# A change to a kernel

A Trainium2 kernel in Tile. Each change is traced through the code before it is run; then its result is given, and at the end why.

## The inputs

From the reference program:

~~~python
D_MODEL = 2048
BATCH = 1
SEQ = 256
DEPTH = 1
LRU_WIDTH = D_MODEL
LRU_BLOCKS = 16
LRU_BLOCK_DIM = LRU_WIDTH // LRU_BLOCKS
LRU_C = 8.0
CONV_WIDTH = 4
CONV_LEFT = 2
N_HEADS = 16
N_KV_HEADS = 4
HEAD_DIM = 128
GROUP = N_HEADS // N_KV_HEADS
ATTN_WIDTH = N_HEADS * HEAD_DIM
KV_WIDTH = N_KV_HEADS * HEAD_DIM
WINDOW = 128
BLOCK = 128
ROPE_THETA = 500000.0
ROT_DIM = HEAD_DIM // 4
NORM_EPS = 1e-6
IN_SPLITS = (LRU_WIDTH, LRU_WIDTH, ATTN_WIDTH, KV_WIDTH, KV_WIDTH, ATTN_WIDTH, D_MODEL, D_MODEL)
IN_WIDTH = sum(IN_SPLITS)
kernel_name = 'hybrid_rglru_swa_gqa_encoder_block'
_drawn_inputs = setup_inputs
def setup_inputs(seed: int = 0) -> dict:
    key = jax.random.key(seed)
    ks = jax.random.split(key, 16)
    def nrm(k, shape, fan_in):
        return jax.random.normal(k, shape, jnp.float32) * (fan_in ** -0.5)
    L = DEPTH
    x = jax.random.normal(ks[0], (BATCH, SEQ, D_MODEL), jnp.float32)
    norm_pre_w = 1.0 + 0.02 * jax.random.normal(ks[1], (L, D_MODEL), jnp.float32)
    w_in = nrm(ks[2], (L, D_MODEL, IN_WIDTH), D_MODEL)
    conv_w = nrm(ks[3], (L, CONV_WIDTH, LRU_WIDTH), CONV_WIDTH)
    conv_b = 0.01 * jax.random.normal(ks[4], (L, LRU_WIDTH), jnp.float32)
    lru_w_r = nrm(ks[5], (L, 2, LRU_BLOCKS, LRU_BLOCK_DIM, LRU_BLOCK_DIM), LRU_BLOCK_DIM)
    lru_b_r = 0.01 * jax.random.normal(ks[6], (L, 2, LRU_WIDTH), jnp.float32)
    lru_w_i = nrm(ks[7], (L, 2, LRU_BLOCKS, LRU_BLOCK_DIM, LRU_BLOCK_DIM), LRU_BLOCK_DIM)
    lru_b_i = 0.01 * jax.random.normal(ks[8], (L, 2, LRU_WIDTH), jnp.float32)
    a_c = jax.random.uniform(ks[9], (L, 2, LRU_WIDTH), jnp.float32, minval=0.9, maxval=0.999)
    sig = a_c ** (1.0 / LRU_C)
    lru_lambda = jnp.log(sig) - jnp.log1p(-sig)
    attn_sink = jax.random.normal(ks[10], (L, N_HEADS), jnp.float32)
    w_proj_a = nrm(ks[11], (L, LRU_WIDTH, D_MODEL), LRU_WIDTH)
    w_proj_b = nrm(ks[12], (L, ATTN_WIDTH, D_MODEL), ATTN_WIDTH)
    w_out = nrm(ks[13], (L, D_MODEL, D_MODEL), D_MODEL)
    norm_post_w = 1.0 + 0.02 * jax.random.normal(ks[14], (L, D_MODEL), jnp.float32)
    return {'x': x, 'norm_pre_w': norm_pre_w, 'w_in': w_in, 'conv_w': conv_w, 'conv_b': conv_b,
            'lru_w_r': lru_w_r, 'lru_b_r': lru_b_r, 'lru_w_i': lru_w_i, 'lru_b_i': lru_b_i,
            'lru_lambda': lru_lambda, 'attn_sink': attn_sink, 'w_proj_a': w_proj_a,
            'w_proj_b': w_proj_b, 'w_out': w_out, 'norm_post_w': norm_post_w}
def setup_inputs(seed=0):
    import zlib
    import numpy as np
    out = dict(_drawn_inputs(seed))
    spreads = {}
    factors = {'lru_b_r': 27.411, 'lru_b_i': 8.0, 'attn_sink': 8.0, 'norm_post_w': 11.267}
    for name, (base, spread) in spreads.items():
        noise = np.random.default_rng([zlib.crc32(name.encode()), seed]).standard_normal(out[name].shape)
        drawn = base * np.exp(spread * noise) if base else spread * noise
        out[name] = __import__('jax').numpy.asarray(drawn.astype(out[name].dtype))
    for name, factor in factors.items():
        out[name] = (out[name] * factor).astype(out[name].dtype)
    return out
~~~

## The kernel

This version passes the check below.

~~~python
import numpy as np
from contextlib import ExitStack
import concourse.bass as bass
import concourse.tile as tile
from concourse import mybir
F32 = mybir.dt.float32
F32R = mybir.dt.float32r
AF = mybir.ActivationFunctionType
ALU = mybir.AluOpType
PSUM = bass.MemoryType.PSUM
P = 128
D = 2048
S = 256
KT = D // P
HEADS = 16
KV = 4
ROT = 32
EPS = 1e-6
UNITS = 31
EARLY = 4
AHEAD = 4
DECAY = 12
SPIN = 10
G = 1
LRU0 = 12
HEAD0 = 5
FIRST = 8
ROWS = 10
U0, GL0, Q0, K0, V0, GA0, ML0, MA0 = 0, 2048, 4096, 6144, 6656, 7168, 9216, 11264
PV_NORM = 0
PV_CW = 16
PV_CB = PV_CW + 64
PV_BR = PV_CB + 16
PV_BI = PV_BR + 32
PV_LAM = PV_BI + 32
PV_SINK = PV_LAM + 32
PV_N = PV_SINK + 16
def load_plan():
    plan = []
    def quad(m, c):
        plan.extend(("quad", m, c, i) for i in range(4))
    def pair(m, c, n):
        plan.extend(("blk", m, c + (n + i) * P, 0) for i in range(2))
    quad("w_in", U0)
    for i in range(8):
        if i < EARLY:
            pair("w_in", ML0, 2 * i)
        pair("w_in", GL0, 2 * i)
        pair("w_in", GA0, 2 * i)
        if i < 6:
            pair("w_in", U0, 2 * i + 4)
    pair("w_in", K0, 0)
    pair("w_in", K0, 2)
    quad("w_in", V0)
    fill = []
    for i in range(8):
        if i >= EARLY:
            fill.append(("w_in", ML0, 2 * i))
        fill.append(("w_proj_a", 0, 2 * i))
    for i in range(4):
        pair("w_in", Q0, 4 * i)
        pair("w_in", Q0, 4 * i + 2)
        for f in fill[2 * i:2 * i + 2]:
            pair(*f)
    for f in fill[8:]:
        pair(*f)
    for i in range(AHEAD):
        pair("w_in", MA0, 2 * i)
    for i in range(8):
        pair("w_proj_b", 0, 2 * i)
        if i + AHEAD < 8:
            pair("w_in", MA0, 2 * (i + AHEAD))
    for c in range(4):
        quad("w_out", c * 512)
    return plan
def body(ctx, tc, x, xT, wall, wlru, pvec, npost, ident_d, mask_d, rope_d, out):
    nc = tc.nc
    const = ctx.enter_context(tc.tile_pool(name="const", bufs=1))
    units = ctx.enter_context(tc.tile_pool(name="units", bufs=UNITS))
    ring = ctx.enter_context(tc.tile_pool(name="ring", bufs=3))
    small = ctx.enter_context(tc.tile_pool(name="small", bufs=2))
    psum = ctx.enter_context(tc.tile_pool(name="psum", bufs=4, space=PSUM))
    ctx.enter_context(tc.manual_schedule())
    def unit(name, dt=F32, shape=(P, 4, S)):
        return units.tile(list(shape), dt, tag="u", name=name)
    def bank(name, shape=(P, 2, S)):
        return psum.tile(list(shape), F32, tag="bg", name=name, bufs=4)
    def banks(name, shape=(P, 2, 2, S)):
        return psum.tile(list(shape), F32, tag="mm", name=name, bufs=2)
    def half_unit(name, tag, dt=F32, bufs=2):
        return small.tile([P, 2, S], dt, tag=tag, name=name, bufs=bufs)
    def pair_unit(name):
        return unit(name, F32R, (P, 2, 2, S))
    def tiny(name, n=2):
        return small.tile([P, n], F32, tag="tiny", name=name, bufs=24)
    def parts_of(h, l, src, cast=nc.scalar.copy):
        cast(h, src)
        nc.vector.tensor_tensor(l, src, h.bitcast(F32), ALU.subtract)
    plan = load_plan()
    steps, due = [], {}
    now = [0]
    def at(hs, fn):
        assert hs >= now[0], (hs, now[0])
        due.setdefault(hs, []).append(fn)
    first = {}
    def early(hs, fn):
        first[hs] = fn
    def soon(fn, d=1):
        at(now[0] + d, fn)
    raws, parts = {}, {}
    def fetch(i):
        if i >= len(plan) or i in raws:
            return
        raws[i] = ring.tile([P, 2048], F32, tag="raw", name=f"raw{i}", bufs=3)
        nc.sync.dma_start(raws[i], wall[i])
    def split(q, c=0, w=1024, cast=nc.scalar.copy):
        i, h = q // 2, q % 2
        if i >= len(plan):
            return
        if c == 0:
            parts[q] = [ring.tile([P, 1024], F32R, tag=f"w{s}", name=f"w{s}{i}_{h}", bufs=5) for s in "hl"]
        wh, wl = parts[q]
        parts_of(wh[:, c:c + w], wl[:, c:c + w], raws[i][:, h * 1024 + c:h * 1024 + c + w], cast)
    def mm3(ps, wh, wl, xh, xl, start, stop):
        nc.tensor.matmul(ps, wh, xh, start=start, stop=False)
        nc.tensor.matmul(ps, wh, xl, start=False, stop=False)
        nc.tensor.matmul(ps, wl, xh, start=False, stop=stop)
    def add_pair(name, act, done, spare=False, wide=True):
        got = {}
        def half(j, h, wh, wl):
            if j == 0 and h == 0:
                if wide:
                    got["ps"] = banks(name)
                else:
                    got["ps"] = bank(name) if spare else banks(name, (P, 2, S))
            ps = got["ps"][:, j]
            for k in range(8 * h, 8 * h + 8):
                sl = slice((k % 8) * P, (k % 8 + 1) * P)
                a = act[k // 2][:, k % 2]
                if not wide:
                    mm3(ps, wh[:, sl], wl[:, sl], a[:, 0], a[:, 1], k == 0, k == KT - 1)
                    continue
                if k > 0:
                    nc.tensor.matmul(ps[:, 1], wl[:, sl], a[:, 0], start=False, stop=False)
                nc.tensor.matmul(ps, wh[:, sl], a, start=k == 0, stop=k == KT - 1)
                if k == 0:
                    nc.tensor.matmul(ps[:, 1], wl[:, sl], a[:, 0], start=False, stop=False)
            if j == 1 and h == 1:
                soon(lambda: done(total(got["ps"]) if wide else got["ps"]))
        for j in range(2):
            steps.append(("blk", lambda h, wh, wl, j=j: half(j, h, wh, wl)))
    def total(ps):
        t = half_unit("total", "lo", F32, 1)
        nc.scalar.copy(t, ps[:, :, 1])
        nc.vector.tensor_tensor(t, ps[:, :, 0], t, ALU.add)
        return t
    def add_rows(name, act, done, spare=False, last=False):
        got, held = [], []
        def products(t, g, h, wh, wl):
            ts = slice(t * P, (t + 1) * P)
            for j in range(2):
                k = 4 * g + 2 * h + j
                sl = slice(j * 512, (j + 1) * 512)
                a = act[k // 2][:, k % 2, :, ts]
                mm3(got[t], a[:, 0], a[:, 1], wh[:, sl], wl[:, sl], k == 0, k == KT - 1)
        def half(g, h, wh, wl):
            if g == 0 and h == 0:
                if spare:
                    got.extend(bank(f"{name}{t}", (P, 512)) for t in range(2))
                else:
                    ps = banks(name, (P, 2, 512))
                    got.extend(ps[:, t] for t in range(2))
            products(0, g, h, wh, wl)
            if last and g >= 2:
                held.append((1, g, h, wh, wl))
            else:
                products(1, g, h, wh, wl)
            if g == 3 and h == 1:
                if last:
                    done(0, got[0])
                    for a in held:
                        products(*a)
                    done(1, got[1])
                else:
                    soon(lambda: [done(t, got[t]) for t in range(2)])
        for g in range(4):
            steps.append(("quad", lambda h, wh, wl, g=g: half(g, h, wh, wl)))
    warm = const.tile([P, 1], F32, name="warm")
    eps = const.tile([P, 1], F32, name="eps")
    ones = const.tile([P, P], F32, name="ones")
    nc.gpsimd.memset(ones, 1.0)
    nc.gpsimd.memset(warm, 0.0)
    nc.gpsimd.memset(eps, EPS)
    nc.scalar.activation(warm, warm, AF.Sigmoid)
    spin = bank("spin", (P, 512))
    for _ in range(SPIN):
        nc.tensor.matmul(spin[:, 0:P], ones, ones, start=True, stop=True)
    pv = const.tile([P, PV_N], F32, name="pv")
    nc.scalar.dma_start(pv, pvec)
    norm = lambda k: pv[:, PV_NORM + k:PV_NORM + k + 1]
    ident = const.tile([P, P], F32, name="ident")
    mask = const.tile([P, 2, S], F32, name="mask")
    rope = const.tile([ROT, 2, S], F32, name="rope")
    rbc = const.tile([P, S], F32, name="rbc")
    xt = [unit(f"xT{i}") for i in range(4)]
    xs = []
    raws[0] = ring.tile([P, 2048], F32, tag="raw", name="raw0", bufs=3)
    for j in range(4):
        nc.sync.dma_start(xt[0][:, j], xT[0, :, j])
        nc.sync.dma_start(raws[0][:, j * 512:(j + 1) * 512], wall[0, :, j * 512:(j + 1) * 512])
    for i in (1, 2):
        for j in (0, 2):
            nc.sync.dma_start(xt[i][:, j:j + 2], xT[i, :, j:j + 2])
            if j == 0:
                raws[i] = ring.tile([P, 2048], F32, tag="raw", name=f"raw{i}", bufs=3)
            nc.sync.dma_start(raws[i][:, j * 512:(j + 2) * 512], wall[i, :, j * 512:(j + 2) * 512])
    nc.sync.dma_start(xt[3], xT[3])
    def scale_x(i, j):
        if j % 2 == 0:
            xs.append(pair_unit(f"xs{2 * i + j // 2}"))
        h, l = xs[-1][:, j % 2, 0], xs[-1][:, j % 2, 1]
        nc.scalar.activation(h, xt[i][:, j], AF.Copy, scale=norm(4 * i + j))
        nc.vector.scalar_tensor_tensor(l, xt[i][:, j], norm(4 * i + j), h.bitcast(F32), ALU.mult, ALU.subtract)
    for j in range(4):
        scale_x(0, j)
        split(j // 2, j % 2 * 512, 512, nc.vector.tensor_copy if j == 0 else nc.scalar.copy)
    for j in range(4):
        scale_x(1, j)
        if j % 2 == 1:
            split(2 + j // 2)
    sq = {}
    def square(i):
        sq[i] = unit(f"sq{i}")
        nc.scalar.activation(sq[i], xt[i], AF.Square)
    def sq_add(i):
        nc.vector.tensor_tensor(sq[0], sq[0], sq.pop(i), ALU.add)
    def row_sum():
        a = sq[0]
        nc.vector.tensor_tensor(a[:, 0:2], a[:, 0:2], a[:, 2:4], ALU.add)
        nc.vector.tensor_tensor(a[:, 0], a[:, 0], a[:, 1], ALU.add)
    def row_scale():
        rps = bank("rps")
        nc.tensor.matmul(rps[:, 0], ones, sq.pop(0)[:, 0], start=True, stop=True)
        nc.scalar.activation(rbc, rps[:, 0], AF.Sqrt, scale=1.0 / D, bias=eps)
        nc.vector.reciprocal(rbc, rbc)
    for j in range(4):
        at(j // 2, lambda j=j: scale_x(2, j))
    early(2, lambda: [scale_x(3, j) for j in range(4)])
    for i in range(4):
        at(i, lambda i=i: square(i))
    for i in range(1, 4):
        at(2 + i, lambda i=i: sq_add(i))
    at(6, row_sum)
    at(ROWS, row_scale)
    rtok = const.tile([P, 2], F32, name="rtok")
    def token_scale():
        for t in range(2):
            dg = small.tile([P, P], F32, tag="diag", name=f"diag{t}", bufs=1)
            nc.vector.tensor_tensor(dg, rbc[:, t * P:(t + 1) * P], ident, ALU.mult)
            nc.scalar.activation(dg, dg, AF.Copy, accum_out=rtok[:, t:t + 1])
    at(40, token_scale)
    def load_tables():
        nc.sync.dma_start(ident, ident_d)
        nc.sync.dma_start(mask, mask_d)
        nc.sync.dma_start(rope, rope_d)
    at(20, load_tables)
    ups = []
    def u_quad(g, h, wh, wl):
        if g == 0 and h == 0:
            ups.extend(banks(f"u_ps{b}") for b in range(2))
        for j in range(2):
            k = 4 * g + 2 * h + j
            a = xs[k // 2][:, k % 2]
            for n, (w, m) in enumerate(((wh, 0), (wh, 1), (wl, 0))):
                for b in range(4):
                    sl = slice(j * 512 + b * P, j * 512 + (b + 1) * P)
                    nc.tensor.matmul(ups[b // 2][:, b % 2, 0], w[:, sl], a[:, m], start=k == 0 and n == 0, stop=k == KT - 1 and n == 2)
    for g in range(4):
        steps.append(("quad", lambda h, wh, wl, g=g: u_quad(g, h, wh, wl)))
    upads = {}
    def upad_tile(n):
        t = small.tile([P, 2, S + 3], F32, tag="upad", name=f"upad{n}", bufs=2)
        nc.gpsimd.memset(t[:, :, 0:2], 0.0)
        nc.gpsimd.memset(t[:, :, S + 2:S + 3], 0.0)
        upads[n] = t
        return t
    def scaled(dst, ps):
        nc.vector.tensor_tensor(dst, ps, rbc.unsqueeze(1).to_broadcast([P, 2, S]), ALU.mult)
    def evac_quad(n):
        scaled(upad_tile(n)[:, :, 2:2 + S], ups[n // 2][:, :, 0])
    at(ROWS + 1, lambda: evac_quad(0))
    at(ROWS + 1, lambda: evac_quad(2))
    cpos = const.tile([P, 32], F32, name="cpos")
    cneg = const.tile([P, 32], F32, name="cneg")
    lam = pv[:, PV_LAM:PV_LAM + 32]
    ab, e, den, s2, pl, rl = (const.tile([P, 32], F32, name=f"sp_{n}") for n in ("ab", "e", "den", "s2", "pl", "rl"))
    horner = lambda n: lambda: nc.vector.scalar_tensor_tensor(pl, pl, 1.0 / n, s2, ALU.add, ALU.mult)
    for i, fn in enumerate([
        lambda: nc.vector.scalar_tensor_tensor(ab, lam, -1.0, lam, ALU.mult, ALU.max),
        lambda: nc.scalar.activation(e, ab, AF.Exp, scale=-1.0),
        lambda: nc.vector.tensor_scalar(den, e, 2.0, None, ALU.add),
        lambda: nc.vector.reciprocal(den, den),
        lambda: nc.vector.tensor_tensor(e, e, den, ALU.mult),
        lambda: nc.vector.tensor_tensor(s2, e, e, ALU.mult),
        lambda: nc.vector.tensor_scalar(pl, s2, 1.0 / 19, None, ALU.mult),
        *(horner(n) for n in (17, 15, 13, 11, 9, 7, 5, 3)),
        lambda: nc.vector.scalar_tensor_tensor(pl, pl, 1.0, e, ALU.add, ALU.mult),
        lambda: nc.vector.tensor_scalar(rl, lam, -8.0, 0.0, ALU.mult, ALU.max),
        lambda: nc.vector.scalar_tensor_tensor(cpos, pl, 16.0, rl, ALU.mult, ALU.add),
        lambda: nc.vector.tensor_scalar(cneg, cpos, -1.0, None, ALU.mult),
    ]):
        at(DECAY + i // 2, fn)
    sgl, sga = [], []
    ya, yb = [None] * 8, [None] * 8
    def lru_pair(n, b):
        v = {}
        def load():
            v["raw"] = unit(f"lraw{n}", F32, (P, 1024))
            nc.sync.dma_start(v["raw"], wlru[n // 2])
        def weights():
            v["wh"] = unit(f"lwh{n}", F32R, (P, 1024))
            v["wl"] = unit(f"lwl{n}", F32R, (P, 1024))
            parts_of(v["wh"], v["wl"], v.pop("raw"))
        def conv(j):
            if j == 0:
                v["u"] = half_unit(f"uu{n}", "uu")
            up = upads[n]
            u = v["u"][:, j]
            cw = pv[:, PV_CW + (n + j) * 4:PV_CW + (n + j) * 4 + 4]
            cb = pv[:, PV_CB + n + j:PV_CB + n + j + 1]
            nc.vector.tensor_scalar(u, up[:, j, 0:S], cw[:, 0:1], cb, ALU.mult, ALU.add)
            for tap in range(1, 4):
                nc.vector.scalar_tensor_tensor(u, up[:, j, tap:tap + S], cw[:, tap:tap + 1], u, ALU.mult, ALU.add)
            if j == 1:
                upads.pop(n)
        def u_parts():
            v["uh"] = half_unit(f"uh{n}", "ph", F32R, 1)
            v["ul"] = half_unit(f"ul{n}", "pl", F32R, 1)
            parts_of(v["uh"], v["ul"], v["u"])
        def gates(j):
            for d in range(2):
                ps = v["g", j, d] = bank(f"gate{n}_{j}{d}")
                for g in range(2):
                    c = j * 512 + (2 * g + d) * P
                    mm3(ps[:, g], v["wh"][:, c:c + P], v["wl"][:, c:c + P], v["uh"][:, j], v["ul"][:, j], True, True)
        def sigmoids(j):
            if j == 0:
                v["gr"] = unit(f"gr{n}")
                v["gi"] = unit(f"gi{n}")
            for d in range(2):
                ps = v.pop(("g", j, d))
                b = d * 16 + n + j
                nc.scalar.activation(v["gr"][:, 2 * d + j], ps[:, 0], AF.Sigmoid, bias=pv[:, PV_BR + b:PV_BR + b + 1])
                nc.scalar.activation(v["gi"][:, 2 * d + j], ps[:, 1], AF.Sigmoid, bias=pv[:, PV_BI + b:PV_BI + b + 1])
        def gated():
            for d in range(2):
                nc.vector.tensor_tensor(v["gi"][:, 2 * d:2 * d + 2], v["gi"][:, 2 * d:2 * d + 2], v["u"], ALU.mult)
        def decays(key, f, c, d):
            if d == 0:
                v[key] = unit(f"{key}{n}")
            for j in range(2):
                b = d * 16 + n + j
                nc.scalar.activation(v[key][:, 2 * d + j], v["gr"][:, 2 * d + j], f, scale=c[:, b:b + 1])
        def scale1():
            nc.vector.scalar_tensor_tensor(v["th"], v["gr"], 1.0, v["th"], ALU.add, ALU.mult)
        def scans():
            a, h, b = v["a"], v["gr"], v["gi"]
            for j in range(2):
                nc.vector.tensor_tensor_scan(h[:, j], a[:, j], b[:, j], 0.0, ALU.mult, ALU.add)
                nc.vector.tensor_tensor_scan(h[:, 2 + j, ::-1], a[:, 2 + j, ::-1], b[:, 2 + j, ::-1], 0.0, ALU.mult, ALU.add)
        def gate_out():
            h = v["gr"]
            y = sgl[n // 4][:, n % 4:n % 4 + 2]
            nc.vector.tensor_tensor(h[:, 0:2], h[:, 0:2], h[:, 2:4], ALU.add)
            nc.vector.tensor_tensor(y, h[:, 0:2], y, ALU.mult)
            v.clear()
        def y_parts():
            q = n // 2
            ya[q] = pair_unit(f"ya{q}")
            parts_of(ya[q][:, :, 0], ya[q][:, :, 1], sgl[n // 4][:, n % 4:n % 4 + 2])
        at(max(b - 4, 7), load)
        for d, fn in (
            (0, lambda: conv(0)), (1, lambda: conv(1)), (2, weights), (3, u_parts),
            (6, lambda: gates(0)), (7, lambda: gates(1)), (7, lambda: sigmoids(0)), (8, lambda: sigmoids(1)),
            (9, lambda: decays("th", AF.Tanh, cpos, 0)), (9, lambda: decays("th", AF.Tanh, cpos, 1)), (9, gated),
            (10, lambda: decays("a", AF.Exp, cneg, 0)), (11, lambda: decays("a", AF.Exp, cneg, 1)),
            (11, lambda: nc.scalar.activation(v["gr"], v["a"], AF.Square)), (12, scale1),
            (13, lambda: nc.scalar.activation(v["th"], v["th"], AF.Sqrt)),
            (16, lambda: nc.vector.tensor_tensor(v["gi"], v["gi"], v["th"], ALU.mult)),
            (17, scans), (19, gate_out),
        ):
            at(b + d + (G if d > 5 else 0), fn)
        at(b + 21 + G, y_parts)
    def silu_evac(units_list, n):
        def done(ps):
            if n % 4 == 0:
                units_list.append(unit(f"sg{n}"))
            dst = units_list[n // 4][:, n % 4:n % 4 + 2]
            sg = half_unit(f"sig{n}", "p")
            scaled(dst, ps)
            nc.scalar.activation(sg, dst, AF.Sigmoid)
            nc.vector.tensor_tensor(dst, dst, sg, ALU.mult)
        return done
    tm, sm, ms = [], [], []
    def gate_evac(units_list, n):
        def done(ps):
            if n % 4 == 0:
                units_list.append(unit(f"mg{n}"))
            t = units_list[n // 4][:, n % 4:n % 4 + 2]
            scaled(t, ps)
            nc.scalar.activation(t, t, AF.Sigmoid)
        return done
    add_ml = lambda i, spare=False: add_pair(f"ml{i}", xs, gate_evac(tm, 2 * i), spare, i >= EARLY)
    b = LRU0
    for c in range(8):
        if c < EARLY:
            add_ml(c, c == 0)
        add_pair(f"gl{2 * c}", xs, silu_evac(sgl, 2 * c), c == 0, c > 0)
        add_pair(f"ga{2 * c}", xs, silu_evac(sga, 2 * c), c == 0 and EARLY == 0)
        if c < 6:
            n = 2 * c + 4
            add_pair(f"u{n}", xs, lambda ps, n=n: scaled(upad_tile(n)[:, :, 2:2 + S], ps))
        lru_pair(2 * c, b)
        b += 16 if c < EARLY else 12
    swap = [(i + 16) % 32 for i in range(32)]
    def add_heads(name, then):
        v = {}
        def evac(n):
            def done(ps):
                v[n] = half_unit(f"{name}f{n}", "uu")
                scaled(v[n], ps)
                for d in range(4):
                    soon(lambda d=d: rotate(n, d), d + 1)
            return done
        def rotate(n, d):
            t = v[n]
            r = t[0:ROT]
            if d == 0:
                v["s"] = small.tile([ROT, 2, S], F32, tag="upad", name=f"{name}s{n}", bufs=2)
                nc.vector.stream_shuffle(v["s"], r, swap)
                nc.vector.tensor_tensor(r, r, rope[:, 0].unsqueeze(1).to_broadcast([ROT, 2, S]), ALU.mult)
            elif d == 1:
                s = v["s"]
                nc.vector.tensor_tensor(s, s, rope[:, 1].unsqueeze(1).to_broadcast([ROT, 2, S]), ALU.mult)
                nc.vector.tensor_tensor(r, r, s, ALU.add)
            elif d == 2:
                if n == 0:
                    v["h"], v["l"] = unit(f"{name}h", F32R), unit(f"{name}l", F32R)
                parts_of(v["h"][:, n:n + 2], v["l"][:, n:n + 2], t)
            elif n == 2:
                then(v["h"], v["l"])
                v.clear()
        for n in (0, 2):
            add_pair(f"{name}{n}", xs, evac(n))
    kv = {}
    add_heads("k", lambda h, l: kv.update(kh=h, kl=l))
    def v_evac(t, ps):
        if t == 0:
            kv["vh"], kv["vl"] = (unit(f"v{s}", F32R, (P, 2, 512)) for s in "hl")
        vh, vl = kv["vh"][:, t], kv["vl"][:, t]
        nc.scalar.activation(vh, ps, AF.Copy, scale=rtok[:, t:t + 1])
        nc.vector.scalar_tensor_tensor(vl, ps, rtok[:, t:t + 1], vh.bitcast(F32), ALU.mult, ALU.subtract)
    add_rows("v_ps", xs, v_evac)
    def head(hd, qh, ql, b):
        g, j = hd // 4, hd % 4
        sk = pv[:, PV_SINK + hd:PV_SINK + hd + 1]
        ts = [slice(t * P, (t + 1) * P) for t in range(2)]
        v = {}
        def scores():
            v["sc"] = bank(f"sc{hd}")
            for t in range(2):
                mm3(v["sc"][:, t], qh[:, j, ts[t]], ql[:, j, ts[t]], kv["kh"][:, g], kv["kl"][:, g], True, True)
        def expo():
            p = v["p"] = half_unit(f"p{hd}", "p")
            sc = v.pop("sc")
            m, nm, es = tiny(f"m{hd}"), tiny(f"nm{hd}"), tiny(f"es{hd}")
            dn = v["dn"] = tiny(f"dn{hd}")
            for t in range(2):
                nc.vector.tensor_tensor_reduce(p[:, t], sc[:, t], mask[:, t], P ** -0.5, sk, ALU.add, ALU.max, m[:, t:t + 1])
            nc.vector.tensor_scalar(nm, m, -1.0, None, ALU.mult)
            for t in range(2):
                nc.scalar.activation(p[:, t], p[:, t], AF.Exp, bias=nm[:, t:t + 1], accum_out=dn[:, t:t + 1])
            nc.scalar.activation(es, nm, AF.Exp, bias=sk)
            v["es"] = es
        def normalise():
            dn, rd = v["dn"], tiny(f"rd{hd}")
            nc.vector.tensor_tensor(dn, dn, v["es"], ALU.add)
            nc.vector.reciprocal(rd, dn)
            for t in range(2):
                nc.vector.tensor_scalar(v["p"][:, t], v["p"][:, t], rd[:, t:t + 1], None, ALU.mult)
        def flip():
            v["pt"] = bank(f"pt{hd}")
            for kt in range(2):
                for t in range(2):
                    nc.tensor.transpose(v["pt"][:, kt, ts[t]], v["p"][:, t, ts[kt]], ident)
        def p_parts():
            v["h"] = half_unit(f"ph{hd}", "ph", F32R, 1)
            v["l"] = half_unit(f"pl{hd}", "pl", F32R, 1)
            parts_of(v["h"], v["l"], v.pop("pt"))
        def values():
            v["o"] = bank(f"o{hd}")
            ks = slice(g * P, (g + 1) * P)
            for kt in range(2):
                mm3(v["o"][:, 0], kv["vh"][:, kt, ks], kv["vl"][:, kt, ks], v["h"][:, kt], v["l"][:, kt], kt == 0, kt == 1)
        def gate_out():
            y = sga[g][:, j]
            nc.vector.tensor_tensor(y, v["o"][:, 0], y, ALU.mult)
            v.clear()
        for d, fn in ((0, scores), (1, expo), (2, normalise), (4, flip), (5, p_parts), (7, values), (8, gate_out)):
            at(b + d, fn)
    def yb_parts(q):
        yb[q] = pair_unit(f"yb{q}")
        n = q % 2 * 2
        parts_of(yb[q][:, :, 0], yb[q][:, :, 1], sga[q // 2][:, n:n + 2])
    def heads(g):
        def then(h, l):
            b = now[0] + HEAD0
            for j in range(4):
                head(4 * g + j, h, l, b + 4 * j)
            if g == 3:
                for q in range(8):
                    at(b + 22 + q, lambda q=q: yb_parts(q))
        return then
    def add_pa(i):
        def done(ps):
            t = tm[i // 2][:, i % 2 * 2:i % 2 * 2 + 2]
            nc.vector.tensor_tensor(t, ps, t, ALU.mult)
        add_pair(f"pa{i}", ya, done)
    def add_pb(i):
        def done(ps):
            ms.append(pair_unit(f"ms{i}"))
            t, g = (a[i // 2][:, i % 2 * 2:i % 2 * 2 + 2] for a in (tm, sm))
            nc.vector.tensor_tensor(g, ps, g, ALU.mult)
            nc.vector.tensor_tensor(g, t, g, ALU.add)
            parts_of(ms[i][:, :, 0], ms[i][:, :, 1], g)
        add_pair(f"pb{i}", yb, done)
    add_ma = lambda i: add_pair(f"ma{i}", xs, gate_evac(sm, 2 * i))
    fill = []
    for i in range(8):
        if i >= EARLY:
            fill.append((add_ml, i))
        fill.append((add_pa, i))
    for i in range(4):
        add_heads(f"q{i}", heads(i))
        for f, n in fill[2 * i:2 * i + 2]:
            f(n)
    for f, n in fill[8:]:
        f(n)
    for i in range(AHEAD):
        add_ma(i)
    for i in range(8):
        add_pb(i)
        if i + AHEAD < 8:
            add_ma(i + AHEAD)
    npt, xr, yw = [], [[], []], [[], []]
    so = [const.tile([P, 4], F32, name=f"so{t}") for t in range(2)]
    bias = [const.tile([P, 1], F32, name=f"ob{t}") for t in range(2)]
    def load_tail():
        for h in range(2):
            sl = slice(h * 1024, (h + 1) * 1024)
            npt.append(unit(f"np{h}", F32, (P, 1024)))
            nc.sync.dma_start(npt[h], npost[:, sl])
            for t in range(2):
                xr[t].append(unit(f"xr{t}{h}", F32, (P, 1024)))
                yw[t].append(unit(f"yw{t}{h}", F32, (P, 1024)))
                nc.sync.dma_start(xr[t][h], x[t * P:(t + 1) * P, sl])
    at(2 * len(steps) + 2, load_tail)
    def o_evac(c):
        def done(t, ps):
            cs = slice((c % 2) * 512, (c % 2 + 1) * 512)
            junk = small.tile([P, 512], F32, tag="p", name=f"junk{c}{t}", bufs=2)
            sums, bb = so[t], bias[t]
            nc.scalar.activation(junk, ps, AF.Square, accum_out=sums[:, c:c + 1])
            if c == 3:
                nc.scalar.activation(bb, sums[:, 3:4], AF.Sqrt, scale=1.0 / D, bias=bb)
            nc.vector.tensor_tensor(yw[t][c // 2][:, cs], ps, npt[c // 2][:, cs], ALU.mult)
            if c == 2:
                nc.vector.tensor_tensor(sums[:, 0:1], sums[:, 0:1], sums[:, 1:2], ALU.add)
                nc.vector.tensor_tensor(sums[:, 0:1], sums[:, 0:1], sums[:, 2:3], ALU.add)
                nc.vector.tensor_scalar(bb, sums[:, 0:1], 1.0 / D, EPS, ALU.mult, ALU.add)
                if t == 1:
                    nc.scalar.activation(warm, eps, AF.Sqrt)
            if c == 3:
                nc.vector.reciprocal(bb, bb)
                for q in range(4):
                    cs = slice((q % 2) * 512, (q % 2 + 1) * 512)
                    y = yw[t][q // 2][:, cs]
                    nc.vector.scalar_tensor_tensor(y, y, bb, xr[t][q // 2][:, cs], ALU.mult, ALU.add)
                    eng = nc.sync if q % 2 == 0 else nc.scalar
                    eng.dma_start(out[t * P:(t + 1) * P, q * 512:(q + 1) * 512], y)
        return done
    for c in range(4):
        add_rows(f"o{c}_", ms, o_evac(c), True, c == 3)
    assert [s[0] for s in steps] == [p[0] for p in plan]
    for i, (_, half) in enumerate(steps):
        for h in range(2):
            now[0] = hs = 2 * i + h
            if h == 0:
                fetch(i + 3)
            if hs in first:
                first.pop(hs)()
            if hs < FIRST:
                split(hs + 4)
            for fn in due.pop(hs, ()):
                fn()
            if hs >= FIRST:
                split(hs + 4)
            half(h, *parts.pop(hs))
    while due:
        now[0] += 1
        for fn in due.pop(now[0], ()):
            fn()
def pack_weights(w):
    loads = []
    for kind, m, c, i in load_plan():
        if kind == "quad":
            a = w[m].reshape(4, 4, P, -1)[i, :, :, c:c + 512].transpose(1, 0, 2)
        else:
            a = w[m].reshape(KT, P, -1)[:, :, c:c + P].transpose(1, 0, 2)
        loads.append(a.reshape(P, 2048))
    g = np.stack([w["lru_w_r"], w["lru_w_i"]]).reshape(2, 2, 8, 2, P, P)
    return np.stack(loads), g.transpose(2, 4, 3, 0, 1, 5).reshape(8, P, 1024)
def tables():
    t = np.arange(S)
    dist = np.abs(t[:, None] - t[None, :])
    mask = np.where(dist <= 128, 0.0, -1e30).astype(np.float32).reshape(2, P, S).transpose(1, 0, 2)
    inv = np.float32(500000.0) ** (-np.arange(0, ROT, 2, dtype=np.float32) / np.float32(ROT))
    ang = (inv[:, None] * t[None, :].astype(np.float32)).astype(np.float64)
    c, s = np.cos(ang), np.sin(ang)
    rope = np.stack([np.concatenate([c, c]), np.concatenate([-s, s])], axis=1).astype(np.float32)
    return np.eye(P, dtype=np.float32), np.ascontiguousarray(mask), np.ascontiguousarray(rope)
def kernel(**inputs):
    import concourse.bacc as bacc
    from concourse.bass_utils import run_bass_kernel_spmd
    v = {k: np.asarray(a) for k, a in inputs.items()}
    x = v["x"][0]
    w = {k: v[k][0] for k in ("w_in", "w_proj_a", "w_proj_b", "w_out", "lru_w_r", "lru_w_i")}
    cols = lambda a, n: a.reshape(n, P).T
    pvec = np.concatenate([
        cols(v["norm_pre_w"][0], 16),
        v["conv_w"][0].reshape(4, 16, P).transpose(2, 1, 0).reshape(P, 64),
        cols(v["conv_b"][0], 16),
        cols(v["lru_b_r"][0], 32),
        cols(v["lru_b_i"][0], 32),
        cols(v["lru_lambda"][0], 32),
        np.broadcast_to(v["attn_sink"][0][None, :], (P, HEADS)),
    ], axis=1)
    ident, mask, rope = tables()
    wall, wlru = pack_weights(w)
    arrays = {
        "x": x,
        "xT": x.T.reshape(4, 4, P, S).transpose(0, 2, 1, 3),
        "wall": wall,
        "wlru": wlru,
        "pvec": pvec,
        "npost": np.broadcast_to(v["norm_post_w"][0][None, :], (P, D)),
        "ident": ident,
        "mask": mask,
        "rope": rope,
    }
    arrays = {f"{k}_dram": np.ascontiguousarray(a) for k, a in arrays.items()}
    nc = bacc.Bacc("TRN2", target_bir_lowering=False, num_devices=1, dynamic_dma_scratch_size=1024)
    args = [nc.dram_tensor(k, a.shape, mybir.dt.from_np(a.dtype), kind="ExternalInput").ap() for k, a in arrays.items()]
    args.append(nc.dram_tensor("out_dram", (S, D), F32, kind="ExternalOutput").ap())
    with tile.TileContext(nc) as tc:
        with ExitStack() as ctx:
            body(ctx, tc, *args)
    r = run_bass_kernel_spmd(nc, [arrays], core_ids=[0])
    return r.results[0]["out_dram"].reshape(1, S, D)
~~~

## The check

Each version is built for the chip and then run in the instruction-level simulator with its race detector on. The run must end, and the outputs must be finite and agree with the reference within bounds. A version can fail by a data race, a semaphore race, a deadlock, NaN or inf, wrong values, a read of memory that it has not written, or a refusal by the build. The simulator fills memory that was never written with NaN and refuses most reads of bytes that still belong to an earlier tile. Tile gives a tile its slot at its first write; tiles of one tag take their slots in the order in which the code first writes them, while other ready work may be reordered; a deadlock over slots is found when the kernel is built.

## Change 1, to the kernel above

~~~diff
--- before.py
+++ after.py
@@ -16,13 +16,14 @@
 KV = 4
 ROT = 32
 EPS = 1e-6
-UNITS = 31
-EARLY = 4
-AHEAD = 4
+UNITS = 32
 DECAY = 12
 SPIN = 10
 G = 1
-LRU0 = 12
+LRU0 = 13
+BETWEEN = {1: 1, 3: 2, 5: 3}
+XN = 11
+PACE = (16,) * 6 + (12,) * 2
 HEAD0 = 5
 FIRST = 8
 ROWS = 10
@@ -42,34 +43,23 @@
     def pair(m, c, n):
         plan.extend(("blk", m, c + (n + i) * P, 0) for i in range(2))
     quad("w_in", U0)
+    quad("w_in", ML0)
     for i in range(8):
-        if i < EARLY:
-            pair("w_in", ML0, 2 * i)
         pair("w_in", GL0, 2 * i)
         pair("w_in", GA0, 2 * i)
         if i < 6:
             pair("w_in", U0, 2 * i + 4)
-    pair("w_in", K0, 0)
-    pair("w_in", K0, 2)
+        if i in BETWEEN:
+            quad("w_in", ML0 + BETWEEN[i] * 512)
+    quad("w_in", K0)
     quad("w_in", V0)
-    fill = []
-    for i in range(8):
-        if i >= EARLY:
-            fill.append(("w_in", ML0, 2 * i))
-        fill.append(("w_proj_a", 0, 2 * i))
-    for i in range(4):
-        pair("w_in", Q0, 4 * i)
-        pair("w_in", Q0, 4 * i + 2)
-        for f in fill[2 * i:2 * i + 2]:
-            pair(*f)
-    for f in fill[8:]:
-        pair(*f)
-    for i in range(AHEAD):
-        pair("w_in", MA0, 2 * i)
-    for i in range(8):
-        pair("w_proj_b", 0, 2 * i)
-        if i + AHEAD < 8:
-            pair("w_in", MA0, 2 * (i + AHEAD))
+    for c in range(4):
+        quad("w_in", Q0 + c * 512)
+        quad("w_proj_a", c * 512)
+    for c in range(4):
+        quad("w_in", MA0 + c * 512)
+    for c in range(4):
+        quad("w_proj_b", c * 512)
     for c in range(4):
         quad("w_out", c * 512)
     return plan
@@ -125,35 +115,30 @@
         nc.tensor.matmul(ps, wh, xh, start=start, stop=False)
         nc.tensor.matmul(ps, wh, xl, start=False, stop=False)
         nc.tensor.matmul(ps, wl, xh, start=False, stop=stop)
-    def add_pair(name, act, done, spare=False, wide=True):
+    def add_pair(name, act, done):
         got = {}
         def half(j, h, wh, wl):
             if j == 0 and h == 0:
-                if wide:
-                    got["ps"] = banks(name)
-                else:
-                    got["ps"] = bank(name) if spare else banks(name, (P, 2, S))
+                got["ps"] = banks(name)
             ps = got["ps"][:, j]
-            for k in range(8 * h, 8 * h + 8):
-                sl = slice((k % 8) * P, (k % 8 + 1) * P)
-                a = act[k // 2][:, k % 2]
-                if not wide:
-                    mm3(ps, wh[:, sl], wl[:, sl], a[:, 0], a[:, 1], k == 0, k == KT - 1)
-                    continue
-                if k > 0:
-                    nc.tensor.matmul(ps[:, 1], wl[:, sl], a[:, 0], start=False, stop=False)
-                nc.tensor.matmul(ps, wh[:, sl], a, start=k == 0, stop=k == KT - 1)
-                if k == 0:
-                    nc.tensor.matmul(ps[:, 1], wl[:, sl], a[:, 0], start=False, stop=False)
+            def row(wide):
+                for k in range(8 * h, 8 * h + 8):
+                    sl = slice((k % 8) * P, (k % 8 + 1) * P)
+                    a = act[k // 2][:, k % 2]
+                    if wide:
+                        nc.tensor.matmul(ps, wh[:, sl], a, start=k == 0, stop=k == KT - 1)
+                    else:
+                        nc.tensor.matmul(ps[:, 1], wl[:, sl], a[:, 0], start=False, stop=False)
+            row(h == 0)
+            row(h == 1)
             if j == 1 and h == 1:
-                soon(lambda: done(total(got["ps"]) if wide else got["ps"]))
+                soon(lambda: done(got["ps"]))
         for j in range(2):
             steps.append(("blk", lambda h, wh, wl, j=j: half(j, h, wh, wl)))
-    def total(ps):
+    def total(dst, ps):
         t = half_unit("total", "lo", F32, 1)
         nc.scalar.copy(t, ps[:, :, 1])
-        nc.vector.tensor_tensor(t, ps[:, :, 0], t, ALU.add)
-        return t
+        nc.vector.tensor_tensor(dst, ps[:, :, 0], t, ALU.add)
     def add_rows(name, act, done, spare=False, last=False):
         got, held = [], []
         def products(t, g, h, wh, wl):
@@ -200,7 +185,7 @@
     norm = lambda k: pv[:, PV_NORM + k:PV_NORM + k + 1]
     ident = const.tile([P, P], F32, name="ident")
     mask = const.tile([P, 2, S], F32, name="mask")
-    rope = const.tile([ROT, 2, S], F32, name="rope")
+    rope = const.tile([P, 2, 2, ROT], F32, name="rope")
     rbc = const.tile([P, S], F32, name="rbc")
     xt = [unit(f"xT{i}") for i in range(4)]
     xs = []
@@ -243,6 +228,22 @@
         nc.tensor.matmul(rps[:, 0], ones, sq.pop(0)[:, 0], start=True, stop=True)
         nc.scalar.activation(rbc, rps[:, 0], AF.Sqrt, scale=1.0 / D, bias=eps)
         nc.vector.reciprocal(rbc, rbc)
+    xn = []
+    def weigh(i):
+        for j in range(4):
+            nc.scalar.activation(xt[i][:, j], xt[i][:, j], AF.Copy, scale=norm(4 * i + j))
+    def normal(i):
+        t = xt[i]
+        nc.vector.tensor_tensor(t, t, rbc.unsqueeze(1).to_broadcast([P, 4, S]), ALU.mult)
+    def xn_parts(i):
+        for j in range(2):
+            a = pair_unit(f"xn{2 * i + j}")
+            xn.append(a)
+            parts_of(a[:, :, 0], a[:, :, 1], xt[i][:, 2 * j:2 * j + 2])
+    for i in range(4):
+        at(6 + i, lambda i=i: weigh(i))
+        at(XN + i, lambda i=i: normal(i))
+        at(XN + 1 + i, lambda i=i: xn_parts(i))
     for j in range(4):
         at(j // 2, lambda j=j: scale_x(2, j))
     early(2, lambda: [scale_x(3, j) for j in range(4)])
@@ -258,9 +259,9 @@
             dg = small.tile([P, P], F32, tag="diag", name=f"diag{t}", bufs=1)
             nc.vector.tensor_tensor(dg, rbc[:, t * P:(t + 1) * P], ident, ALU.mult)
             nc.scalar.activation(dg, dg, AF.Copy, accum_out=rtok[:, t:t + 1])
-    at(40, token_scale)
+    at(ROWS + 3, token_scale)
+    at(6, lambda: nc.sync.dma_start(ident, ident_d))
     def load_tables():
-        nc.sync.dma_start(ident, ident_d)
         nc.sync.dma_start(mask, mask_d)
         nc.sync.dma_start(rope, rope_d)
     at(20, load_tables)
@@ -397,70 +398,73 @@
                 units_list.append(unit(f"sg{n}"))
             dst = units_list[n // 4][:, n % 4:n % 4 + 2]
             sg = half_unit(f"sig{n}", "p")
-            scaled(dst, ps)
+            total(dst, ps)
             nc.scalar.activation(sg, dst, AF.Sigmoid)
-            nc.vector.tensor_tensor(dst, dst, sg, ALU.mult)
+            soon(lambda: nc.vector.tensor_tensor(dst, dst, sg, ALU.mult))
         return done
+    def u_evac(n):
+        return lambda ps: total(upad_tile(n)[:, :, 2:2 + S], ps)
     tm, sm, ms = [], [], []
-    def gate_evac(units_list, n):
-        def done(ps):
-            if n % 4 == 0:
-                units_list.append(unit(f"mg{n}"))
-            t = units_list[n // 4][:, n % 4:n % 4 + 2]
-            scaled(t, ps)
-            nc.scalar.activation(t, t, AF.Sigmoid)
+    def gate_evac(units_list, c, scale=1.0):
+        def done(t, ps):
+            if t == 0:
+                units_list.append(unit(f"mg{c}", F32, (P, 2, 512)))
+            nc.scalar.activation(units_list[c][:, t], ps, AF.Sigmoid, scale=rtok[:, t:t + 1] if scale is None else scale)
         return done
-    add_ml = lambda i, spare=False: add_pair(f"ml{i}", xs, gate_evac(tm, 2 * i), spare, i >= EARLY)
+    add_rows("ml0_", xs, gate_evac(tm, 0, None), True)
     b = LRU0
     for c in range(8):
-        if c < EARLY:
-            add_ml(c, c == 0)
-        add_pair(f"gl{2 * c}", xs, silu_evac(sgl, 2 * c), c == 0, c > 0)
-        add_pair(f"ga{2 * c}", xs, silu_evac(sga, 2 * c), c == 0 and EARLY == 0)
+        add_pair(f"gl{2 * c}", xn, silu_evac(sgl, 2 * c))
+        add_pair(f"ga{2 * c}", xn, silu_evac(sga, 2 * c))
         if c < 6:
-            n = 2 * c + 4
-            add_pair(f"u{n}", xs, lambda ps, n=n: scaled(upad_tile(n)[:, :, 2:2 + S], ps))
+            add_pair(f"u{2 * c + 4}", xn, u_evac(2 * c + 4))
+        if c in BETWEEN:
+            add_rows(f"ml{BETWEEN[c]}_", xn, gate_evac(tm, BETWEEN[c]))
         lru_pair(2 * c, b)
-        b += 16 if c < EARLY else 12
-    swap = [(i + 16) % 32 for i in range(32)]
+        b += PACE[c]
     def add_heads(name, then):
         v = {}
-        def evac(n):
-            def done(ps):
-                v[n] = half_unit(f"{name}f{n}", "uu")
-                scaled(v[n], ps)
-                for d in range(4):
-                    soon(lambda d=d: rotate(n, d), d + 1)
-            return done
-        def rotate(n, d):
-            t = v[n]
-            r = t[0:ROT]
-            if d == 0:
-                v["s"] = small.tile([ROT, 2, S], F32, tag="upad", name=f"{name}s{n}", bufs=2)
-                nc.vector.stream_shuffle(v["s"], r, swap)
-                nc.vector.tensor_tensor(r, r, rope[:, 0].unsqueeze(1).to_broadcast([ROT, 2, S]), ALU.mult)
-            elif d == 1:
-                s = v["s"]
-                nc.vector.tensor_tensor(s, s, rope[:, 1].unsqueeze(1).to_broadcast([ROT, 2, S]), ALU.mult)
-                nc.vector.tensor_tensor(r, r, s, ALU.add)
-            elif d == 2:
-                if n == 0:
-                    v["h"], v["l"] = unit(f"{name}h", F32R), unit(f"{name}l", F32R)
-                parts_of(v["h"][:, n:n + 2], v["l"][:, n:n + 2], t)
-            elif n == 2:
+        def evac(t, ps):
+            if t == 0:
+                v["t"] = unit(f"{name}t", F32, (P, 2, 512))
+            nc.scalar.copy(v["t"][:, t], ps)
+            if t == 1:
+                soon(rotate)
+                soon(flip, 2)
+                for q in range(2):
+                    soon(lambda q=q: part(q), 3 + q)
+        def rotate():
+            r = v["t"].rearrange("p t (h d) -> p t h d", h=4)
+            both = small.tile([P, 2, 2, 4, ROT], F32, tag="turn", name=f"{name}r", bufs=1)
+            c, m = both[:, 0], both[:, 1]
+            table = lambda i, a, b: rope[:, :, i, a:b].unsqueeze(2).to_broadcast([P, 2, 4, b - a])
+            half = ROT // 2
+            nc.vector.tensor_tensor(m[:, :, :, 0:half], r[:, :, :, half:ROT], table(1, 0, half), ALU.mult)
+            nc.vector.tensor_tensor(m[:, :, :, half:ROT], r[:, :, :, 0:half], table(1, half, ROT), ALU.mult)
+            nc.vector.tensor_tensor(c, r[:, :, :, 0:ROT], table(0, 0, ROT), ALU.mult)
+            nc.vector.tensor_tensor(r[:, :, :, 0:ROT], c, m, ALU.add)
+        def flip():
+            for q in range(2):
+                v[q] = bank(f"{name}p{q}")
+                for j in range(2):
+                    n = 2 * q + j
+                    for t in range(2):
+                        nc.tensor.transpose(v[q][:, j, t * P:(t + 1) * P], v["t"][:, t, n * P:(n + 1) * P], ident)
+        def part(q):
+            if q == 0:
+                v["h"], v["l"] = unit(f"{name}h", F32R), unit(f"{name}l", F32R)
+            parts_of(v["h"][:, 2 * q:2 * q + 2], v["l"][:, 2 * q:2 * q + 2], v[q])
+            if q == 1:
                 then(v["h"], v["l"])
                 v.clear()
-        for n in (0, 2):
-            add_pair(f"{name}{n}", xs, evac(n))
+        add_rows(f"{name}_", xn, evac)
     kv = {}
     add_heads("k", lambda h, l: kv.update(kh=h, kl=l))
     def v_evac(t, ps):
         if t == 0:
             kv["vh"], kv["vl"] = (unit(f"v{s}", F32R, (P, 2, 512)) for s in "hl")
-        vh, vl = kv["vh"][:, t], kv["vl"][:, t]
-        nc.scalar.activation(vh, ps, AF.Copy, scale=rtok[:, t:t + 1])
-        nc.vector.scalar_tensor_tensor(vl, ps, rtok[:, t:t + 1], vh.bitcast(F32), ALU.mult, ALU.subtract)
-    add_rows("v_ps", xs, v_evac)
+        parts_of(kv["vh"][:, t], kv["vl"][:, t], ps)
+    add_rows("v_ps", xn, v_evac)
     def head(hd, qh, ql, b):
         g, j = hd // 4, hd % 4
         sk = pv[:, PV_SINK + hd:PV_SINK + hd + 1]
@@ -521,37 +525,40 @@
                 for q in range(8):
                     at(b + 22 + q, lambda q=q: yb_parts(q))
         return then
-    def add_pa(i):
-        def done(ps):
-            t = tm[i // 2][:, i % 2 * 2:i % 2 * 2 + 2]
-            nc.vector.tensor_tensor(t, ps, t, ALU.mult)
-        add_pair(f"pa{i}", ya, done)
-    def add_pb(i):
-        def done(ps):
-            ms.append(pair_unit(f"ms{i}"))
-            t, g = (a[i // 2][:, i % 2 * 2:i % 2 * 2 + 2] for a in (tm, sm))
+    def add_pa(c):
+        def done(t, ps):
+            g = tm[c][:, t]
             nc.vector.tensor_tensor(g, ps, g, ALU.mult)
-            nc.vector.tensor_tensor(g, t, g, ALU.add)
-            parts_of(ms[i][:, :, 0], ms[i][:, :, 1], g)
-        add_pair(f"pb{i}", yb, done)
-    add_ma = lambda i: add_pair(f"ma{i}", xs, gate_evac(sm, 2 * i))
-    fill = []
-    for i in range(8):
-        if i >= EARLY:
-            fill.append((add_ml, i))
-        fill.append((add_pa, i))
+        add_rows(f"pa{c}_", ya, done)
+    def add_pb(c):
+        held = {}
+        def done(t, ps):
+            g = sm[c][:, t]
+            nc.vector.tensor_tensor(g, ps, g, ALU.mult)
+            nc.vector.tensor_tensor(g, tm[c][:, t], g, ALU.add)
+            if t == 1:
+                soon(flip)
+                for q in range(2):
+                    soon(lambda q=q: part(q), 2 + q)
+        def flip():
+            for q in range(2):
+                held[q] = bank(f"ms_ps{c}{q}")
+                for j in range(2):
+                    n = 2 * q + j
+                    for t in range(2):
+                        nc.tensor.transpose(held[q][:, j, t * P:(t + 1) * P], sm[c][:, t, n * P:(n + 1) * P], ident)
+        def part(q):
+            a = pair_unit(f"ms{2 * c + q}")
+            ms.append(a)
+            parts_of(a[:, :, 0], a[:, :, 1], held.pop(q))
+        add_rows(f"pb{c}_", yb, done)
     for i in range(4):
         add_heads(f"q{i}", heads(i))
-        for f, n in fill[2 * i:2 * i + 2]:
-            f(n)
-    for f, n in fill[8:]:
-        f(n)
-    for i in range(AHEAD):
-        add_ma(i)
-    for i in range(8):
+        add_pa(i)
+    for i in range(4):
+        add_rows(f"ma{i}_", xn, gate_evac(sm, i))
+    for i in range(4):
         add_pb(i)
-        if i + AHEAD < 8:
-            add_ma(i + AHEAD)
     npt, xr, yw = [], [[], []], [[], []]
     so = [const.tile([P, 4], F32, name=f"so{t}") for t in range(2)]
     bias = [const.tile([P, 1], F32, name=f"ob{t}") for t in range(2)]
@@ -627,7 +634,8 @@
     inv = np.float32(500000.0) ** (-np.arange(0, ROT, 2, dtype=np.float32) / np.float32(ROT))
     ang = (inv[:, None] * t[None, :].astype(np.float32)).astype(np.float64)
     c, s = np.cos(ang), np.sin(ang)
-    rope = np.stack([np.concatenate([c, c]), np.concatenate([-s, s])], axis=1).astype(np.float32)
+    rope = np.stack([np.concatenate([c, c]), np.concatenate([-s, s])]).astype(np.float32)
+    rope = rope.reshape(2, ROT, 2, P).transpose(3, 2, 0, 1)
     return np.eye(P, dtype=np.float32), np.ascontiguousarray(mask), np.ascontiguousarray(rope)
 def kernel(**inputs):
     import concourse.bacc as bacc
~~~

### Trace

1. The diff in order.
- Constants: `UNITS` 31→32, `LRU0` 12→13; `BETWEEN`, `XN`, `PACE` are new; `EARLY` and `AHEAD` go.
- `load_plan`: ml, K, Q, pa, MA, pb become quads.
- `add_pair`: wide products are grouped apart from narrow ones, in one `mm` tile; `done` gets raw PSUM and `total(dst, ps)` writes a destination.
- `rope` becomes [P,2,2,32].
- `weigh`, `normal`, `xn_parts`: in place on `xt`, plus eight `xn` units.
- `token_scale` moves to 13 and the `ident` load to 6.
- Gates become token-major ([P,2,512]); K and Q are rotated token-major (tag `turn`) and flipped through `bg` banks.
- pa and pb become rows; pb flips its result into `ms`.
- The host repacks `rope`.

2. Plan against steps. The plan holds 4 (u) + 4 (ml0) + 44 blocks + 12 (BETWEEN) + 8 (k, v) + 32 (q, pa) + 16 (ma) + 16 (pb) + 16 (out) = 152 loads, so hs runs 0..303. The steps are added in the order u, ml0, [gl, ga, u, ml], k, v, q/pa, ma, pb, o. Kinds and matrices agree, and the assert over kinds holds. No use of `EARLY`, `AHEAD`, `swap` or `add_ml` remains.

3. Is `xn` written before gl0 reads it? gl0 starts at hs 16. `square(i)` reads `xt` at 0..3 and `scale_x` by 2, `weigh(i)` overwrites at 6..9, `row_scale` makes `rbc` at 10, `normal(i)` runs at 11..14 and `xn_parts(i)` at 12..15. All eight entries exist by 15, since dues run before `half`. The value is x·w·rbc, so dropping `scaled` in the u, gl, ga and K paths, and the `rtok` scale in the V path, is consistent. u quad 0 still uses `xs`, with `scaled`.

4. ml0 uses `xs`, whose rows lack the norm scale. `gate_evac(tm, 0, None)` supplies `rtok[:, t:t+1]`. `rtok` is written at 13 from `rbc` (10) and `ident` (DMA at 6); ml0's done runs at 16. Token rows sit on partitions, so a [P,1] scale is the right form.

5. Accumulation in `add_pair`. At h=0, `row(True)` runs k=0..7 with `start` only at k=0, covering the whole [P,2,S] bank; the eight narrow products then add to `ps[:,1]`. At h=1 the narrow k=8..15 come first, then wide, with stop at k=15 over the whole bank. Could the clear wipe another group? The Trainium skill's PSUM page says a starting matmul clears its whole 2 KiB bank; each j owns exactly one bank, and the start comes first. `total` adds columns 0 and 1, the full three-product sum.

6. upad order, two slots. evac 0 and 2 at 11; pair bases b are 13, 29, 45, 61, 77, 93, 109, 121 with conv at b and b+1. u4 is evacuated at 28 (slot of 0, read 13–14), u6 at 40 (slot of 2, read 29–30), u8 at 60 (45–46), u10 at 72 (61–62), u12 at 92 (77–78), u14 at 104 (93–94). Each is written before its own conv: u4 28<45, u14 104<121.

7. LRU products. `gate_out` at b+20: 33, ..., 129, 141. The gl evacuations with the deferred multiply end by 21 (first) and 125 (last). `cpos` and `cneg` finish at 12+9=21, before the first decays at 23. `ya[7]` comes at 143; pa0 starts at 152.

8. bg banks (4). The early set is spin, ml0 twice at 8 and rps at 10: exactly four, and spin is finished. ml0 ends at 16; the first gates at 20 and 21 take four before the sigmoids free them. k flips at 138, after the last sigmoids at 130. q1 flips at 170, where the heads' `expo` and `p_parts`, inserted earlier, have released sc and pt; two banks join at most one or two others. o0 holds two at 272 and the pb3 flip takes two at 273, freed at 274 and 275: four, which fits.

9. Unit slots, where a deadlock looked likely. Around 123: xn 8, tm 4, sga 4, sgl 1, ya 6 = 23, plus lru12's gr, gi, th, a, plus lru14's raw, wh, wl = 30. At 144: xn 8, tm 4, sga 4, ya 8, kv 4 = 28. q0 takes a temporary at 152 and h, l at 155, giving 30. The q1 temporary at 168 makes 31, with its last access at flip 170. At 171 q1's h and l arrive while q0's are still needed by `scores` at 161+12=173: 28+2+2 = 32.

10. Does that 32 include the temporary? It stays in `v["t"]` until 172, but a release depends on a tile's accessors, not the Python name; the passing code never drops its `xt` list yet reuses those slots. So 32 of 32, and no wait points forward. q2 at 187 (q1 used until 189) and q3 at 203 (q2 until 205) repeat the 32. Later counts fall: at most 27 during yb, 24 during pb, and about 18 at `load_tail` (274).

11. SBUF bytes. Units 131072; ring 24576+40960; small: lo 2048, uu 4096, ph and pl 4096, p 4096, tiny up to 768, diag 512, upad about 4160, turn 2048 = 21824; const about 6688 with rope now 512. The sum is 225120. Against 229376 less the 1024 scratch the code requests, 228352, about 3.2 KB remains.

12. Rotation operands. `r` is [P,2,4,128] and slices [P,2,4,16]: three free dimensions per operand. `table` gives [P,2,1,n] broadcast over 4 heads; the skill's DVE page lists a tensor_tensor layout with three 3-D patterns. Host table `[p,t,i,d]`: i=0 is cos, i=1 is −sin then +sin. m[0:16]=r[16:32]·(−s) and m[16:32]=r[0:16]·s match the old shuffle by 16. The in-place add comes after all reads. All operands start at partition 0. `rope` loads at 20, first read at 137.

13. Flip layout. Transposing `v["t"][:, t, n*P...]` puts head n's dims on partitions and tokens t·128 along the bank, giving h as [P,4,S] as `head` expects. The transposes are F32 with an F32 `ident`, like the head flip. `parts_of` reads one PSUM input and one SBUF input.

14. Tail order. q3's then runs at 204, heads start at 209, the last `gate_out` is at 229, and `yb_parts` run 231..238 before pb0 at 240. pb3's done is at 272, flip 273, parts 274 and 275. o0 reads `ms[k//2]`, reaching `ms[6]` at 278 and `ms[7]` at 279. Entries are appended in order 2c+q, matching feature blocks 4c+2q+j.

15. Weighing. No fault was followed to a failure. The riskiest point is the unit pool filled to 32 at 171, closed by `UNITS = 32` with the temporary's last access in `flip` at 170; next is SBUF space, whose exact limit is not printed. The forecast is a pass.

Verdict before the run: it passes the check (chance of passing: 83 in 100).

### Result

The version passed the check.

## Why change 1 passed

A near version deadlocked:

~~~text
DeadlockException: Deadlock detected!
Tile raw90_4734 (needed by I-4735, InstDMACopy from kernel.py::105) is waiting for a slot of tag 'raw' of pool 'ring' (bufs=3); all of that tag's slots are held by raw87_4547, raw88_4610, raw89_4678.
[cut]
~~~

From that version to this one:

~~~diff
--- before.py
+++ after.py
@@ -17,5 +17,5 @@
 ROT = 32
 EPS = 1e-6
-UNITS = 31
+UNITS = 32
 DECAY = 12
 SPIN = 10
~~~

The tightest place is tag "u" when q1's parts begin, at half-step 171. Live then are xn 8, tm 4, sga 4, ya 8 and kv 4, so 28. q0's h and l are still due at its last `scores` (161 + 12 = 173), and `part(0)` writes q1's h and l: 28 + 2 + 2 = 32. `UNITS = 32` covers this exactly, because `v["t"]` has its last access in `flip` at 170.

With 31, q1's l finds no slot. Likely chain: the Vector subtract of `parts_of` stalls, so both banks from q1's `flip` stay held. o of head 1 (its `gate_out` queued behind on Vector) and pt of head 2 take the other two "bg" banks. The `scores` at 173 that would free q0's parts then finds no fifth.

The message fits. `split(175)`, the second half of raw87, is issued at 171 after that subtract, so raw87, raw88 and raw89 stay held, and raw90, fetched at 174, waits. The part of it shown names only tag "raw", the symptom. The rule comes from the code and the message: `bufs` must cover the live tiles wherever the release sits behind the stalled write.

On a chip. No chip run of this version is shown, and a pass in the simulator leaves that open.

The trace in hindsight. The forecast was right. Step 9 decided it: 28 + 2 + 2 = 32 at 171, with q0's parts needed until 173, and the near version's deadlock at 31 confirms that nothing is spare. Step 10's release of the temporary by its last access rather than by its Python name is borne out by the pass. So is step 11's 225120 bytes, recounted, whose exact limit was not printed. The schedule numbers in steps 2, 6, 7, 8 and 14 recount the same.

To carry over. When a change adds tiles to a shared tag, or lengthens their lives, count the live tiles at each hand-over where new ones are written before the old ones' last read, and compare with `bufs`. A deadlock message may name another tag that merely backed up behind the stalled engine.
